# A change to a kernel

A Trainium2 kernel in raw Bass. Each change is traced through the code before it is run; then its result is given, and at the end why.

## The inputs

From the reference program:

~~~python
D_MODEL = 1024
BATCH = 1
SEQ = 1024
DEPTH = 1
DEC_BATCH = 8
DEC_SEQ = 1
PAST_LEN = 8192
PAGE_SIZE = 128
D_MIX = 2 * D_MODEL
D_LRU = D_MIX // 2
D_SSD = D_MIX - D_LRU
LRU_HEADS = 16
LRU_BS = D_LRU // LRU_HEADS
LRU_C = 8.0
SSD_HEAD_DIM = 64
SSD_HEADS = D_SSD // SSD_HEAD_DIM
SSD_GROUPS = 2
SSD_STATE = 128
SSD_CHUNK = 128
D_XBC = D_SSD + 2 * SSD_GROUPS * SSD_STATE
CONV_W = 4
D_FF = 256 * ((8 * D_MODEL // 3 + 255) // 256)
D_IN = 2 * D_LRU + D_SSD + D_XBC + SSD_HEADS
EPS = 1e-6
kernel_name = "hymba_rglru_ssd_macaron_step"
~~~

The reference program's inputs, by name, type and shape:

~~~text
x_prompt: float32 [1, 1024, 1024]
x_sample: float32 [8, 1, 1024]
state_lru_conv: float32 [1, 8, 3, 1024]
state_lru_h: float32 [1, 8, 1024]
state_ssd_conv: float32 [1, 8, 3, 1536]
state_ssd_h: float32 [1, 8, 16, 64, 128]
ffn1_norm: float32 [1, 1024]
ffn1_w_gate: float32 [1, 1024, 2816]
ffn1_w_up: float32 [1, 1024, 2816]
ffn1_w_down: float32 [1, 2816, 1024]
mix_norm: float32 [1, 1024]
w_in: float32 [1, 1024, 4624]
lru_conv_w: float32 [1, 4, 1024]
lru_conv_b: float32 [1, 1024]
lru_gate_a_w: float32 [1, 16, 64, 64]
lru_gate_a_b: float32 [1, 1024]
lru_gate_x_w: float32 [1, 16, 64, 64]
lru_gate_x_b: float32 [1, 1024]
lru_lambda: float32 [1, 1024]
lru_out_norm: float32 [1, 1024]
ssd_conv_w: float32 [1, 4, 1536]
ssd_conv_b: float32 [1, 1536]
ssd_dt_bias: float32 [1, 16]
ssd_a_log: float32 [1, 16]
ssd_d: float32 [1, 16]
ssd_norm: float32 [1, 1024]
w_out: float32 [1, 2048, 1024]
ffn2_norm: float32 [1, 1024]
ffn2_w_gate: float32 [1, 1024, 2816]
ffn2_w_up: float32 [1, 1024, 2816]
ffn2_w_down: float32 [1, 2816, 1024]
final_norm: float32 [1024]
~~~

## The kernel

This version passes the check below. Parts that the changes do not touch are left out, as marked.

~~~python
from contextlib import ExitStack
import concourse.bass as bass
from concourse import mybir
F32 = mybir.dt.float32
F32R = mybir.dt.float32r
ALU = mybir.AluOpType
ACT = mybir.ActivationFunctionType
AX_X = mybir.AxisListType.X
P = 128
PROMPT, DEC = 1024, 8
T = PROMPT + DEC
CHUNKS = 3
CH = T // CHUNKS
DM, DFF = 1024, 2816
KT = DM // P
FT = DFF // P
HEADS, HD, GROUPS, NST = 16, 64, 2, 128
GH = HEADS // GROUPS
QC = 128
NCH = PROMPT // QC
XT = 12
TAPS = 4
HIST = TAPS - 1
# ... lines 24 to 29 left out
HT, QT = T // 2, T // 4
NG = FT - 2
RING = 6
SMALL = 16 * 5
SQUARES = (0, 4, 1, 5, 6, 2, 3, 7)
# ... lines 35 to 42 stand in the diff
V_COLS = 7 * KT
PAR_TAP, PAR_BIAS, PAR_GA, PAR_GX, PAR_LAM, PAR_NEG = 0, 4, 5, 6, 7, 8
PARS = 9
CT = XT + KT
TOK = NCH + 1
# ... lines 48 to 50 left out
PIECES = [slice(0, 388), slice(388, 776), slice(776, T)]
# ... lines 52 to 56 left out
        self.sem, self.base = sem, base
    def past(self, n):
        return self.sem, self.base + n
class Plan:
    def __init__(self):
        self.units, self.at = {}, {}
        self.taken = [0, 0]
    def unit(self, name, src, nk):
        self.units[name] = (len(self.units), src, nk)
    def take(self, name, s):
        self.at[name] = (s, self.taken[s])
        self.taken[s] += 1
# ... lines 69 to 74 left out
def make_plan(d):
# ... lines 76 to 93 left out
        for b, (first, n) in enumerate(FFN_BLOCKS):
# ... lines 95 to 97 left out
        for b, (first, n) in enumerate(FFN_BLOCKS):
# ... lines 99 to 132 left out
    p.before_ffn2 = list(p.taken)
    ffn("2", 0)
    return p
def build(nc, ins, outs):
# ... lines 137 to 146 left out
    U, AT = plan.u, plan.at
    with ExitStack() as ctx:
# ... lines 149 to 158 left out
        def at(name, tile, shape, dt=F32, skip=0):
            return nc.alloc_sbuf_tensor_at(name, [P, *shape], dt, offset=base + tile * TB + 4 * skip)
        rstd = sb("rstd", [P, T])
# ... lines 162 to 172 left out
        dec_dt, dec_a = sb("dec_dt", [P, KT, DEC]), sb("dec_a", [P, KT, DEC])
        turned = sb("turned", [P, TOK])
        small = sb("small", [P, 3, DEC])
        dtw, pick = sb("dtw", [P, KT, 2 * HEADS], F32R), sb("pick", [P, HEADS])
        banks = ctx.enter_context(nc.psum_tensor("banks", [P, 8, 512], F32))
# ... lines 178 to 183 stand in the diff
        a_hi, a_lo = dtw[:, :, 0:HEADS], dtw[:, :, HEADS:2 * HEADS]
        f1 = Names()
        def ffn_tiles(f, tag, x, tt, bb, gate, up, raw, op, sums, stage, late):
            f.tag, f.x = tag, at(f"x{tag}", x, [KT, T])
            f.th = [at(f"mix{tag}_hi{k}", tt + 4 * k, [4, HT], F32R) for k in range(4)]
            f.tl = [at(f"mix{tag}_lo{k}", tt + 4 * k + 2, [4, HT], F32R) for k in range(4)]
            f.tf = [at(f"mix{tag}_{k}", tt + 4 * k + 2, [4, HT]) for k in range(4)]
            f.bh = [at(f"x{tag}_hi{k}", bb + 4 * (k % 4) + k // 4 * 2, [2, HT], F32R) for k in range(KT)]
            f.bl = [at(f"x{tag}_lo{k}", bb + 4 * (k % 4) + k // 4 * 2 + 1, [2, HT], F32R) for k in range(KT)]
            f.g = [[at(f"gate{tag}_{n}", tile, [T]) for n, tile in enumerate(two, 2 * i)] for i, two in enumerate(gate)]
            f.u = [at(f"up{tag}_{n}", tile, [T]) for n, tile in enumerate(up)]
            f.raw = [at(f"raw{tag}_{n}", tile, [KT * P]) for n, tile in enumerate(raw)] + w_raw
# ... lines 196 to 202 stand in the diff
            h += h[0:4] + late
            f.hh = [at(f"h{tag}_hi{j}", a, [T], F32R) for j, (a, b) in enumerate(h)]
            f.hl = [at(f"h{tag}_lo{j}", b, [T], F32R) for j, (a, b) in enumerate(h)]
        f1 = Names()
        ffn_tiles(f1, "1", Y + 4, R0, XB, ((Y + 14, Y + 7), (Y + 6, Y + 15)), (Y + 9, Y + 11), (Y + 4, Y + 8), (Y + 5, Y + 10), Y + 12,
                  (Y + 16, Y + 17), [(Y + 12, Y + 13), (Y + 14, Y + 15)])
        f1.tot = at("total1", Y + 15, [T])
        f1.c = [at(f"square1_{n}", Y + k, [T]) for n, k in enumerate((16, 12, 13))]
# ... lines 211 to 214 left out
        dt_w = at("dt_w", Y + 17, [KT, HEADS], skip=480)
        lam = at("lam", Y + 17, [4, KT], skip=608)
        hsmall = at("hist_part", Y + 17, [CT, DEC], skip=640)
# ... lines 218 to 222 left out
        soft = [at(f"soft{n}", Y + 4, [TOK * HEADS], skip=160 * n) for n in range(4)]
# ... lines 224 to 236 left out
        xdd = [at(f"xdd{g}", Y + 6, [GH, HD], skip=512 * g) for g in range(GROUPS)]
        ht = at("ht", Y + 7, [HEADS, HD])
        btok = at("btok", Y + 8, [GROUPS, P])
        cb = at("cb", Y + 8, [GROUPS, QC], skip=256)
        gates = at("gates", Y + 8, [P], skip=512)
        gates2 = at("gates2", Y + 8, [P], skip=768)
# ... lines 243 to 252 left out
        f2 = Names()
        ffn_tiles(f2, "2", XB + 4, R0, Y, ((XB + 1, XB + 2), (XB + 6, XB + 11)), (XB + 3, Y + 16), (XB + 9, XB + 10), (XB + 4, XB + 5), XB + 7,
                  (Y + 17, XB), [(R0, R0 + 2), (R0 + 4, R0 + 6)])
        f2.tot = at("total3", XB, [T])
        f2.c = f2.u
# ... lines 258 to 261 left out
        f1.g_at, f1.u_at = banks[:, 2:5, 0:CH], banks[:, 5:8, 0:CH]
        s = AT["os", KT - 1, 0][0]
        f1.n_at, f1.n_end = banks[:, 2:4, :], banks[:, 4, :]
        f2.n_at, f2.n_end = pair, banks[:, 2, :]
        f2.g_at, f2.u_at = (whole_set[:, :, 0:CH] for whole_set in (sets[s], sets[1 - s]))
# ... lines 267 to 276 left out
        def counted(name, total):
            one = sem(f"ffn_{name}")
            return Count(one, 0), Count(one, total)
        pairs = FT // 2
        f1.mix_ready, f2.mix_ready = counted("mixes_made", 4)
        f1.mix_hi, f2.mix_hi = counted("mixes_high", 4)
        f1.mix_lo, f2.mix_lo = counted("mixes_split", 8)
        f1.rooted, f2.rooted = counted("root_taken", 3)
        f1.taken, f2.taken = counted("plain_taken", 4)
        f1.t_first, f2.t_first = counted("mix_first", 4)
        f1.sums_ready, f2.sums_ready = counted("weight_sums", NG)
# ... lines 288 to 295 stand in the diff
        f1.h_stored, f2.h_stored = counted("hidden_stored", 32 * pairs)
        f1.hid_hi, f2.hid_hi = counted("hidden_high", FT)
        f1.hidden, f2.hidden = counted("hidden_split", FT)
        f1.raw_landed, f2.raw_landed = zip(*(counted(f"raw_landed{n}", 16 * (NG // 2 + 1)) for n in range(4)))
        f1.stage_landed, f2.stage_landed = zip(*(counted(f"stage_landed{n}", 16 * (FT - 4) // 2) for n in range(2)))
        for f in (f1, f2):
            f.stage_landed += tuple(Count(c.sem, c.base + 16 * NG // 2) for c in f.raw_landed)
# ... lines 303 to 343 left out
        def piece_bank(m, here):
            s = AT["d2", LAST, WHOLE - 1][0] ^ (m < 5)
            first = max(p.start for p in PIECES if p.start <= here.start)
            return sets[s][:, (m - WHOLE) % 3, here.start - first:here.stop - first]
        def sync(sp):
# ... lines 349 to 356 left out
            first = plan.units["g1", 0][1]
            second = plan.units["u1", 0][1]
            sp.dma_start(w_raw[0][:, 0:SIDE], first[:, 0:SIDE]).then_inc(half_landed[0], 16)
            x_tile(0)
            sp.dma_start(w_raw[1][:, 0:SIDE], second[:, 0:SIDE]).then_inc(half_landed[1], 16)
            for k in range(1, 3):
                x_tile(k)
            sp.dma_start(w_raw[0][:, SIDE:], first[:, SIDE:]).then_inc(landed[0], 16)
            x_tile(3)
            sp.dma_start(w_raw[1][:, SIDE:], second[:, SIDE:]).then_inc(landed[1], 16)
# ... lines 367 to 382 left out
            def store_hidden(f, i):
                sp.wait_ge(*f.h_ready.past(i + 1))
                for n in range(2):
                    sp.dma_start(d.hidden[:, 2 * i + n, :], f.u[n][:]).then_inc(f.h_stored.sem, 16)
# ... lines 387 to 391 left out
            def gate_up_groups(f, src):
                for q in range(2):
                    if q:
                        sp.wait_ge(split, U(("u" + f.tag, 1)) + 1)
                    elif f.tag == "1":
# ... lines 397 to 402 left out
                for q in range(2, NG):
# ... lines 404 to 408 left out
            def down(f, src):
                tag = f.tag
                sp.wait_ge(*f.h_stored.past(32 * (NG // 2 - 1)))
                for j in range(2):
                    load_hidden(f, j)
                store_hidden(f, NG // 2 - 1)
                sp.wait_ge(*f.sums_ready.past(NG))
                sp.wait_ge(*f.op_ready.past(7 * (NG - 1)))
# ... lines 417 to 428 left out
                sp.wait_ge(*f.done.past(NOPS))
                for m in ((1, 6) if tag == "1" else (0, 1)):
                    x_again(f, src, m)
                for j in range(2):
                    load_hidden(f, FFN_BLOCKS[1][0] + j)
# ... lines 434 to 440 stand in the diff
                    x_again(f, src, 2)
                store_hidden(f, NG // 2)
                if tag == "1":
                    x_again(f, src, 3)
                sp.wait_ge(*f.h_stored.past(32 * (NG // 2 + 1)))
# ... lines 446 to 456 left out
            def keep(m):
                s, n = AT["d1", LAST, m]
# ... lines 459 to 471 left out
            for q in range(XT):
# ... lines 473 to 480 left out
                if q == 7:
# ... lines 482 to 484 left out
                    for g in range(GROUPS):
                        for m, to in ((g, b_dec[g]), (2 + g, c_dec[g])):
                            sp.dma_start(to[:], d.bc[:, m, :].partition_broadcast(P)).then_inc(bc_landed, 16)
# ... lines 488 to 559 left out
        def gpsimd(pool):
# ... lines 561 to 581 left out
            for n, (s, done, part) in enumerate(((0, half_split, slice(0, SIDE)), (1, half_split, slice(0, SIDE)),
                                                 (0, split, slice(SIDE, KT * P)), (1, split, slice(SIDE, KT * P)))):
                pool.wait_ge(first_high_parts, n + 1)
                pool.tensor_tensor(w_lo[s][:, part], w_raw[s][:, part], w_hi[s][:, part].bitcast(F32),
                                   ALU.subtract).then_inc(done, 1)
# ... lines 587 to 593 left out
            def operand(f, q, name):
                o = number(q, name)
                src, to = source(f, q, name), f.op[o % RING]
                pool.wait_ge(*f.op_high.past(o + 1))
                pool.tensor_tensor(to[:, 1, :], src, to[:, 0, :].bitcast(F32), ALU.subtract).then_inc(f.op_ready.sem, 1)
            def ffn(f, skip=0):
# ... lines 600 to 606 left out
                for b, (first, n) in enumerate(FFN_BLOCKS):
                    for m in range(WHOLE if tag == "2" and b == LAST else KT):
                        if b == 0 and m < 2:
                            last = 2 * (m + 1) + 1
                            pool.wait_ge(*f.done.past(max(o for o in range(NOPS) if o % RING in (last - 1, last)) + 1))
# ... lines 612 to 635 left out
            def total(name, k, tot):
# ... lines 637 to 639 left out
                pool.tensor_tensor(tot[:], tot[:], sqn[:], ALU.add).then_inc(added[name], 1)
            for c in range(NCH):
# ... lines 642 to 644 left out
                skip = o_d()
# ... lines 646 to 673 left out
        def source(f, q, name):
            first, second = f.raw[2 * q % 4], f.raw[2 * q % 4 + 1]
# ... lines 676 to 679 left out
        def tensor(pe):
# ... lines 681 to 703 left out
            def sums(name, tot, adds):
# ... lines 705 to 709 left out
            def sums_ssd(g):
                out = bank_set(("sum", f"ssd{g}"))
                pe.wait_ge(t_split, g + 1)
                for part in (t_hi, t_lo[g]):
                    for c in range(CHUNKS):
                        end = pe.matmul(out[:, c, 0:CH], later_r[:], part[:, c * CH:(c + 1) * CH],
                                        start=(part is t_hi), stop=(part is not t_hi))
                end.then_inc(summed[f"ssd{g}"], 1)
            def plain(f, name, at, ready=None, hook=None):
# ... lines 719 to 721 left out
                for k in range(KT):
                    if hook and k == 4:
                        hook()
# ... lines 725 to 732 left out
            def norm_sum(f, name, adds):
                pe.wait_ge(*f.taken.past(3))
# ... lines 735 to 740 left out
            def norm_spread(f, name):
                pe.wait_ge(*f.rooted.past(2))
                for c in range(TOK):
                    rows = QC if c < NCH else DEC
                    to = f.n_at[:, c // 4, c % 4 * QC:c % 4 * QC + rows] if c < NCH else f.n_end[:, 0:rows]
                    end = pe.matmul(to,
# ... lines 747 to 749 left out
            def second_plain(f):
                name = "ffn" + f.tag
                pe.wait_ge(*f.taken.past(1))
                plain(f, ("g" + f.tag, 1), f.g_at)
                pe.wait_ge(*f.taken.past(2))
                plain(f, ("u" + f.tag, 1), f.u_at, hook=lambda: norm_sum(f, name, KT - 1))
                norm_spread(f, name)
            def group(f, q):
                def own(half, row):
                    return lambda k: (f.bh[4 * half + k][:, row, :], f.bl[4 * half + k][:, row, :])
                def mix(n):
# ... lines 761 to 779 stand in the diff
                    w = f.op[o % RING]
                    for k in range(4):
                        hi, lo = tokens[name](k)
                        for c in range(2):
# ... lines 784 to 790 stand in the diff
                    group(f, q)
# ... lines 792 to 798 stand in the diff
            for _ in range(13):
                pe.matmul(banks[:, 0, 0:P], ones[:], ones[:], start=True, stop=True)
            g, u = plan.u(("g1", 0)), plan.u(("u1", 0))
            gate, up = f1.g_at, f1.u_at
# ... lines 803 to 862 left out
            def dt_widen():
                pe.wait_ge(dt_ready, 1)
                for h in range(HEADS):
                    for n, row in enumerate((dt_tok, a_tok)):
                        to = h // 2 * 2 + n
# ... lines 868 to 886 left out
            def slot(c):
# ... lines 888 to 903 left out
                def seg(g):
# ... lines 905 to 912 left out
                    for n in range(2):
                        to, h = (set1 if g else pair)[:, n, :], g * GH + 4 * n
# ... lines 915 to 1016 left out
            for c, here in enumerate(PIECES):
                for m in range(WHOLE, KT):
                    if c == 0:
                        pe.wait_ge(split, U(("d2", LAST, m)) + 1)
                        if m in (WHOLE, 5):
                            n = AT["d2", LAST, WHOLE - 1][0] ^ (m < 5)
                            pe.wait_ge(set_free[n], plan.taken[n])
# ... lines 1024 to 1033 left out
        def scalar(act):
# ... lines 1035 to 1041 left out
            def root(name, to, scale):
                s, n = AT["sum", name]
                act.wait_ge(summed[name], 1)
                act.activation(cut(to[:]), whole(("sum", name)), ACT.Sqrt, bias=eps[:, 0:1], scale=scale).then_inc(set_free[s], 1)
            def take(name, to):
                s, n = AT[name]
                act.wait_ge(used, U(name) + 1)
                act.activation(cut(to[:]), whole(name), ACT.Copy).then_inc(set_free[s], 1)
            def first_operand(f, k, gain):
                scale = vecs[:, gain + k:gain + k + 1]
                return act.activation(f.bh[k][:], f.x[:, k, :].rearrange("p (a t) -> p a t", a=2), ACT.Copy, scale=scale)
            def mix_first(f, k, gain):
                act.activation(f.tf[k][:, 2, :], f.x[:, k, HT:T], ACT.Copy,
                               scale=vecs[:, gain + k:gain + k + 1]).then_inc(f.t_first.sem, 1)
            def mix_high(f, k):
                act.wait_ge(*f.mix_ready.past(k + 1))
                act.activation(f.th[k][:], f.tf[k][:], ACT.Copy).then_inc(f.mix_hi.sem, 1)
            def taken(f, name, at, to):
                act.wait_ge(used, U(name) + 1)
                act.activation(cut(to[:]), at, ACT.Copy).then_inc(f.taken.sem, 1)
            def norm_root(f, name):
                act.wait_ge(summed[name], 1)
                sums = f.n_at[:, 0, 0:TOK * HEADS].rearrange("p (c h) -> p c h", h=HEADS)
                act.activation(turned[:, 0:NCH], sums[:, 0:NCH, 0], ACT.Sqrt, bias=eps[:, 0:1], scale=1.0 / DM)
                act.activation(turned[0:DEC, NCH:TOK], sums[0:DEC, NCH:TOK, 0], ACT.Sqrt, bias=eps[0:DEC, 0:1],
                               scale=1.0 / DM).then_inc(f.rooted.sem, 1)
            def norm_spread(f, name):
                act.wait_ge(summed[name], 2)
                act.activation(halves(rstd[:, 0:PROMPT]), f.n_at, ACT.Copy)
                act.activation(rstd[:, PROMPT:T], f.n_end[:, 0:DEC], ACT.Copy).then_inc(f.rooted.sem, 1)
            def operand_high(f, o):
                q, name = o // 7, ORDER[o % 7]
                if o >= RING:
                    act.wait_ge(*f.done.past(o - RING + 1))
                elif o >= 2:
# ... lines 1077 to 1080 left out
                if name in ("p1", "p2"):
                    act.wait_ge(*f.raw_landed[2 * q % 4].past(16 * (q // 2 + 1)))
                if name == "p4":
                    act.wait_ge(*f.raw_landed[2 * q % 4 + 1].past(16 * (q // 2 + 1)))
                if name in ("p3", "p5", "p6", "p7"):
                    act.wait_ge(*f.sums_ready.past(q + 1))
                act.activation(f.op[o % RING][:, 0, :], source(f, q, name), ACT.Copy).then_inc(f.op_high.sem, 1)
            def second_pair(f):
                tag = f.tag
                taken(f, ("g" + tag, 1), f.g_at, f.g[0][1])
# ... lines 1091 to 1095 left out
                taken(f, ("u" + tag, 1), f.u_at, f.u[1])
                norm_spread(f, "ffn" + tag)
                for o in range(4, RING):
                    operand_high(f, o)
            def first_silu(f):
                act.wait_ge(*f.scaled.past(1))
                for tile in f.g[0]:
                    last = act.activation(tile[:], tile[:], ACT.Silu)
# ... lines 1104 to 1114 stand in the diff
                if j < 4:
                    act.wait_ge(*f.done.past(number(NG - 1, "p1") + 1))
                elif j < 8:
                    act.wait_ge(*f.done.past(number(NG - 1, "p5") + 1))
                elif j < 16:
                    act.wait_ge(*f.done.past(number(NG - 1, "p3" if j < 12 else "p4") + 1))
                elif j < 20:
# ... lines 1122 to 1133 stand in the diff
                        if q == 0:
                            first_silu(f)
                        if extra:
                            extra()
                        if q % 2:
                            act.wait_ge(*f.scaled.past(q + 1))
# ... lines 1140 to 1142 left out
            def groups_and_down(f, extra):
                for q in range(NG):
                    group(f, q, extra.get(q))
# ... lines 1146 to 1152 left out
            def first_weights(s, landing, part):
                act.wait_ge(landing, 16)
                act.activation(w_hi[s][:, part], w_raw[s][:, part], ACT.Copy).then_inc(first_high_parts, 1)
# ... lines 1156 to 1173 left out
            def second_weights(name):
# ... lines 1175 to 1177 left out
                act.activation(w_hi[u % 2][:], w_raw[u % 2][:], ACT.Copy).then_inc(first_high_parts, 1)
# ... lines 1179 to 1193 left out
            def prepare():
# ... lines 1195 to 1197 left out
                act.activation(lam[:, 1, :], lam[:, 1, :], ACT.Exp, scale=-1.0).then_inc(lam_exp, 1)
            groups_and_down(f1, {1: prepare})
            for m in range(KT):
                freed(("d1", LAST, m))
                act.activation(u_hi[:, m, :], f1.x[:, m, :], ACT.Copy, scale=vecs[:, V_MIX + m:V_MIX + m + 1]).then_inc(u_hi_done, 1)
                square("mix", m, f1.x[:, m, :], m1)
            root("mix", rstd, 1.0 / DM)
            def first_tap(q, raw, acc):
                act.activation(acc[:], raw[:], ACT.Identity,
                               scale=pars[:, q, HIST:HIST + 1], bias=pars[:, q, PAR_BIAS:PAR_BIAS + 1]).then_inc(tap0, 1)
                act.activation(tail[:, q, :], raw[:, PROMPT - HIST:T], ACT.Copy).then_inc(tails, 1)
# ... lines 1209 to 1214 left out
            def bc_copy():
                act.wait_ge(bc_turned, 1)
                act.activation(bc_rows[0:DEC, :], pair[0:DEC, 0, :], ACT.Copy).then_inc(bc_copied, 1)
            def decode_terms(t):
# ... lines 1219 to 1229 left out
                for b in range(DEC):
                    last = act.activation(upd[t % 2][:, b, :], b_dec[g][:, b, :], ACT.Copy, scale=dve_small[:, b:b + 1])
                last.then_inc(dec_terms, 1)
            for q in range(XT):
# ... lines 1234 to 1239 left out
                if q == 3:
                    act.wait_ge(dt_abs, 1)
                    act.activation(soft[0][:], soft[0][:], ACT.Exp, scale=-1.0).then_inc(dt_exp, 1)
# ... lines 1243 to 1249 left out
            def lru_gates(t):
# ... lines 1251 to 1260 left out
                for to, rows, at_rows, cols, bias in ((gate_a, h0, h0, 0, PAR_GA), (gate_x, h0, h1, 0, PAR_GX),
                                                      (gate_a, h1, h1, DEC, PAR_GA), (gate_x, h1, h0, DEC, PAR_GX)):
                    last = sigmoid(to[rows, PROMPT:T], set1[at_rows, 2, cols:cols + DEC], at_rows, bias)
                last.then_inc(gate_read, 1)
                for to, at_rows, bias in ((gate_a, h1, PAR_GA), (gate_x, h0, PAR_GX)):
                    last = sigmoid(halves(to[h1, 0:PROMPT]), pair[at_rows, 0:2, :], at_rows, bias)
                last.then_inc(gate_read, 1)
# ... lines 1268 to 1284 left out
            def seg_terms(c):
                act.wait_ge(seg_done, 2 * c)
                act.wait_ge(a_split, 1)
                for h in range(HEADS):
                    last = act.activation(segr_hi[:, h, :], tri[:], ACT.Copy, scale=a_hi[:, c, h:h + 1].bitcast(F32))
                last.then_inc(segr_ready, 1)
# ... lines 1291 to 1300 left out
            for c in range(NCH):
# ... lines 1302 to 1310 left out
                act.activation(btok[:], set1[:, 2, 0:2 * P].rearrange("p (g n) -> p g n", g=2), ACT.Copy).then_inc(b_read, 1)
# ... lines 1312 to 1332 left out
                if c < NCH - 1:
# ... lines 1334 to 1336 left out
                    act.activation(w_hi[u % 2][:], w_raw[u % 2][:], ACT.Copy).then_inc(lx_high, 1)
# ... lines 1338 to 1356 left out
            def lru_high(k):
                act.wait_ge(mixed_landed, 16 * KT)
                act.wait_ge(outputs_stored, 32)
                act.activation(l_hi[:, k, :], l_f32[:, k, :], ACT.Copy, scale=vecs[:, V_LRU + k:V_LRU + k + 1]).then_inc(l_hi_done, 1)
# ... lines 1361 to 1370 left out
            for k in range(KT):
                if k >= 6:
                    z_square(k)
                act.activation(s_hi[:, k, :], xbc[:, 4 + k, :], ACT.Copy, scale=vecs[:, V_SSD + k:V_SSD + k + 1]).then_inc(s_hi_done, 1)
            for g, t in enumerate((t0, t1)):
                act.wait_ge(added[f"ssd{g}"], 3)
                act.activation(t_hi[:], t[:], ACT.Copy).then_inc(t_hi_done, 1)
# ... lines 1378 to 1392 left out
            def piece_square(c, m):
# ... lines 1394 to 1400 left out
                to = f2.c[m % 2] if m else f2.tot
                for n, here in enumerate(ends(c, m)):
                    if m >= WHOLE:
                        act.wait_ge(piece_read, c * (KT - WHOLE) + m - WHOLE + 1 + n)
                    act.activation(to[:, here], f2.x[:, m, here], ACT.Square).then_inc(squared["final"], 1)
                if c < CHUNKS - 1 or m < KT - 2:
                    piece_gain(c, m)
            def piece_gain(c, m):
                here = PIECES[c]
                act.activation(f2.x[:, m, here], f2.x[:, m, here], ACT.Copy,
                               scale=vecs[:, V_FINAL + m:V_FINAL + m + 1]).then_inc(gained, 1)
            def piece_root(c):
                for n, here in enumerate(ends(c)):
                    act.wait_ge(summed["final"], c + 1 + n)
                    act.activation(rstd[:, here], pair[:, (c + n) % 2, 0:here.stop - here.start], ACT.Sqrt, bias=eps[:, 0:1],
                                   scale=1.0 / DM).then_inc(root_taken, 1)
# ... lines 1417 to 1424 left out
        def vector(dve):
            def add(name, k, f):
                dve.wait_ge(squared[name], k + 1)
                if k:
                    dve.drain()
                    dve.tensor_tensor(f.tot[:], f.tot[:], f.c[k % 2][:], ALU.add).then_inc(added[name], 1)
# ... lines 1431 to 1435 left out
            def scaled(name, to, by, read=None):
                s, n = AT[name]
                dve.wait_ge(used, U(name) + 1)
                return dve.tensor_tensor(cut(to), whole(name), cut(by[:]), ALU.mult).then_inc(set_free[s], 1)
            def low(lo, hi, x, gain, done, count, split_sem):
                dve.wait_ge(done, count)
                dve.scalar_tensor_tensor(lo, x, vecs[:, gain:gain + 1], hi.bitcast(F32), ALU.mult,
                                         ALU.subtract).then_inc(split_sem, 1)
            def norm_turned(f):
                dve.wait_ge(*f.rooted.past(1))
                dve.reciprocal(turned[:, 0:NCH], turned[:, 0:NCH])
                dve.reciprocal(turned[0:DEC, NCH:TOK], turned[0:DEC, NCH:TOK]).then_inc(f.rooted.sem, 1)
            def norm_ready(f):
                dve.wait_ge(*f.rooted.past(3))
            def first_low(f, k, gain, done, split_sem):
                dve.wait_ge(done, k + 1)
                dve.scalar_tensor_tensor(f.bl[k][:], halved(f.x[:, k, :]), vecs[:, gain + k:gain + k + 1],
                                         f.bh[k][:].bitcast(F32), ALU.mult, ALU.subtract).then_inc(split_sem, 1)
            def halved(x):
                return x.rearrange("p (c t) -> p c t", c=2)
            def mixes(f, k, gain):
                to = f.tf[k]
                g0, g1 = (vecs[:, gain + n:gain + n + 1] for n in (k, k + 4))
                dve.wait_ge(*f.t_first.past(k + 1))
                dve.scalar_tensor_tensor(to[:, 0, :], f.x[:, k, 0:HT], g0, to[:, 2, :], ALU.mult, ALU.subtract)
                dve.drain()
                dve.scalar_tensor_tensor(to[:, 1, :], f.x[:, k + 4, HT:T], g1, to[:, 0, :], ALU.mult, ALU.add)
                dve.scalar_tensor_tensor(to[:, 2, :], f.x[:, k + 4, HT:T], g1, to[:, 2, :], ALU.mult, ALU.subtract)
                dve.drain()
                dve.scalar_tensor_tensor(to[:, 3, :], f.x[:, k + 4, 0:HT], g1, to[:, 1, :], ALU.mult,
# ... lines 1466 to 1473 left out
            def weight_sums(f, q):
                first, second = f.raw[2 * q % 4], f.raw[2 * q % 4 + 1]
                a11, a12, a21, a22 = first[:, 0:512], first[:, 512:1024], second[:, 0:512], second[:, 512:1024]
# ... lines 1477 to 1487 left out
            def scale(tile):
                return dve.tensor_tensor(tile[:], tile[:], rstd[:], ALU.mult)
            def product(f, i, n):
                if n == 0:
                    dve.drain()
                    dve.wait_ge(*f.silu.past(i + 1))
                last = dve.tensor_tensor(f.u[n][:], f.g[i % 2][n][:], f.u[n][:], ALU.mult)
# ... lines 1495 to 1535 stand in the diff
                dve.tensor_tensor(f.hl[j][:], f.stage[n][:], f.hh[j][:].bitcast(F32), ALU.subtract).then_inc(f.hidden.sem, 1)
            def groups(f, extra):
                def opening():
                    dve.wait_ge(*f.taken.past(4))
                    norm_ready(f)
                    scale(f.g[0][0])
                first = {"p2": opening, "p6": lambda: scale(f.g[0][1]).then_inc(f.scaled.sem, 1),
                         "p5": lambda: (scale(f.u[0]), scale(f.u[1])), "p7": lambda: product(f, 0, 0),
                         "p3": lambda: (product(f, 0, 1), weight_sums(f, 1))}
                lows = {name: lambda j=j: hidden_low(f, j) for j, name in enumerate(("p2", "p6", "p5", "p7", "p3"))}
                def even(q):
                    return {"p2": lambda: product(f, q // 2, 0), "p6": lambda: product(f, q // 2, 1),
                            "p5": lambda: weight_sums(f, q + 1), "p7": extra.get(q)}
                def odd(q):
# ... lines 1550 to 1564 stand in the diff
                name = ("d" + f.tag, b, m)
                s, n = AT[name]
                if b == 0:
                    dve.wait_ge(x_landed[m], 32 if f.tag == "1" else 64)
                dve.wait_ge(used, U(name) + 1)
                tile = cut(f.x[:, m, :])
                dve.scalar_tensor_tensor(tile, whole(name), 0.5, tile, ALU.mult, ALU.add).then_inc(set_free[s], 1)
            def softplus_start(v, t, magnitude, exponent):
# ... lines 1573 to 1575 left out
                dve.tensor_scalar(t[1], t[0], 2.0, None, ALU.add)
# ... lines 1577 to 1584 left out
            def softplus_series(t, terms):
                for n in terms:
                    dve.drain()
                    dve.scalar_tensor_tensor(t[2], t[2], 1.0 / n, t[1], ALU.add, ALU.mult)
            def softplus_end(v, t):
                dve.drain()
                dve.scalar_tensor_tensor(t[2], t[2], 1.0, t[0], ALU.add, ALU.mult)
                dve.drain()
                dve.scalar_tensor_tensor(v, t[2], 2.0, v, ALU.mult, ALU.add)
# ... lines 1594 to 1606 left out
            def prepare_history():
                dve.wait_ge(small_landed, SMALL)
                for k in range(HIST):
                    to = hsmall if k else hist_sum
# ... lines 1611 to 1616 left out
            def prepare_steps():
# ... lines 1618 to 1624 left out
                for g in (2, 3):
                    dve.drain()
                    last = dve.tensor_tensor(pick[:], pick[:], ident[:, g * 2 * HEADS:(2 * g + 1) * HEADS], ALU.add)
                last.then_inc(dtw_split, 1)
# ... lines 1629 to 1642 left out
            for k in range(1, KT):
                dve.wait_ge(squared["ffn1"], k + 1)
                dve.drain()
                dve.tensor_tensor(f1.tot[:], f1.tot[:], f1.c[k % 3][:], ALU.add).then_inc(added["ffn1"], 1)
# ... lines 1647 to 1681 left out
            def decode(t):
# ... lines 1683 to 1686 left out
                add = upd[t % 2]
                dve.tensor_tensor(state[s][:], state[s][:], add[:], ALU.add).then_inc(state_new, 1)
# ... lines 1689 to 1693 left out
                dve.scalar_tensor_tensor(xd, xd, vecs[:, V_D + t:V_D + t + 1], small[:, 2, :],
                                         ALU.mult, ALU.add).then_inc(dec_y, 1)
# ... lines 1696 to 1752 left out
            def skip_and_state(c, g):
# ... lines 1754 to 1760 left out
                if c == 0:
# ... lines 1762 to 1764 left out
                    dve.tensor_tensor(y, y, diag.rearrange("p (t i) -> p t i", t=4), ALU.add).then_inc(y_done, 1)
                    return
                dve.wait_ge(e2_exp, c)
                part = e2[:, rows, :]
                dve.tensor_tensor(part, part, off.rearrange("p (t i) -> p t i", t=4), ALU.mult).then_inc(off_read, 1)
# ... lines 1770 to 1773 left out
                dve.tensor_tensor(ht[:, mine, :], ht[:, mine, :], carry.rearrange("p (h c) -> p h c", h=GH),
                                  ALU.add).then_inc(state_read, 1)
                dve.drain()
                dve.wait_ge(skip_ready, c + 1)
                dve.tensor_tensor(y, y, part, ALU.add).then_inc(y_done, 1)
# ... lines 1779 to 1790 left out
            def lru_power(t):
                dve.wait_ge(decays, t + 1)
                dve.scalar_tensor_tensor(sq[:], sq[:], 1.0, gate_a[:], ALU.add, ALU.mult).then_inc(power, 1)
# ... lines 1794 to 1798 left out
            def lru_scan(t):
                dve.drain()
                dve.tensor_tensor(decay[:, PROMPT:T], decay[:, PROMPT:T], gate_x[:, PROMPT:T], ALU.add)
                dve.tensor_tensor_scan(decay[:, 0:PROMPT], decay[:, 0:PROMPT], gate_x[:, 0:PROMPT], 0.0, ALU.mult,
                                       ALU.add).then_inc(scanned, 1)
# ... lines 1804 to 1807 left out
            def lru_total(k):
                dve.wait_ge(squared["lru"], k + 1)
                dve.tensor_tensor(tl[:], tl[:], sqn[:], ALU.add).then_inc(added["lru"], 1)
# ... lines 1811 to 1893 left out
            for m in range(KT):
                for g, (r, done) in enumerate(((t0, half_done), (t1, used))):
                    s, n = AT["os", m, g]
                    dve.wait_ge(done, m + 1 if g == 0 else U(("os", m)) + 1)
                    dve.drain()
                    dve.tensor_tensor(cut(rstd[:]), sets[s][:, 0:CHUNKS, 0:CH], cut(r[:]), ALU.mult).then_inc(set_free[s], 1)
                    dve.drain()
                    last = dve.tensor_tensor(f2.x[:, m, :], f2.x[:, m, :], rstd[:], ALU.add)
                last.then_inc(x3_wide, 1)
# ... lines 1903 to 1912 left out
            def piece_residual(c, m):
                for here in ends(c, m) if m >= WHOLE else ():
# ... lines 1915 to 1917 left out
                    dve.scalar_tensor_tensor(tile, piece_bank(m, here), 0.5, tile, ALU.mult, ALU.add).then_inc(piece_read, 1)
            def piece_add(c, m):
                here = PIECES[c]
                dve.wait_ge(squared["final"], c * KT + m + 1)
                if m:
                    dve.drain()
                    dve.tensor_tensor(f2.tot[:, here], f2.tot[:, here], f2.c[m % 2][:, here],
                                      ALU.add).then_inc(added["final"], 1)
# ... lines 1926 to 2042 left out
~~~

## The check

Each version is built for the chip and then run in the instruction-level simulator with its race detector on. The run must end, and the outputs must be finite and agree with the reference within bounds. A version can fail by a data race, a semaphore race, a deadlock, NaN or inf, wrong values, a read of memory that it has not written, or a refusal by the build. The simulator fills memory that was never written with NaN and refuses most reads of bytes that still belong to an earlier tile.

## Change 1, to the kernel above

~~~diff
--- before.py
+++ after.py
@@ -35,8 +35,9 @@
 ORDER = ("p1", "p2", "p6", "p5", "p7", "p3", "p4")
 def number(q, name):
     return 7 * q + ORDER.index(name)
+READS = ("c11", "c22", "c12", "c21")
 def read_number(q, name):
-    return 6 * q + ORDER.index(name)
+    return 4 * q + READS.index(name) + 1
 def stage_of(j):
     return (j % 6, j // 6) if j < 8 else (j % 2, 2 + (j - 8) // 2)
 V_FFN1, V_MIX, V_FFN2, V_FINAL, V_LRU, V_SSD, V_D = (KT * n for n in range(7))
@@ -178,6 +179,10 @@
         set0, set1, pair = banks[:, 0:3, :], banks[:, 3:6, :], banks[:, 6:8, :]
         sets = (set0, set1)
         twos = [banks[:, n:n + 2, 0:QT] for n in (0, 2, 4, 6)]
+        def main_bank(q):
+            return twos[3 if q % 2 else 0]
+        def result_tiles(f, q):
+            return f.u if q % 2 else f.g[(q // 2 + 1) % 2]
         def whole(name):
             return sets[AT[name][0]][:, 0:CHUNKS, 0:CH]
         later_r = sb("later_r", [P, P], F32R)
@@ -196,7 +201,6 @@
             f.op = [at(f"w{tag}_{n}", tile, [2, 512], F32R) for n, tile in enumerate(op)]
             f.op += [w[:].rearrange("p (a n) -> p a n", a=2) for w in (w_hi[0], w_lo[0], w_hi[1], w_lo[1])]
             f.s = [at(f"w_sum{tag}_{n}", sums, [512], skip=512 * n) for n in range(3)]
-            f.p = at(f"part{tag}", sums, [HT], skip=3 * 512)
             f.stage = [at(f"stage{tag}_{n}", tile, [T]) for n, tile in enumerate(stage + raw + gate[1])]
             h = [(bb + 4 * k, bb + 4 * k + 1) for k in range(4)] + [(tt + 4 * k, tt + 4 * k + 2) for k in range(4)]
             h += [(bb + 4 * k + 2, bb + 4 * k + 3) for k in range(4)] + [(tt + 4 * k + 1, tt + 4 * k + 3) for k in range(4)]
@@ -288,8 +292,8 @@
         f1.op_high, f2.op_high = counted("operand_high", 7 * NG)
         f1.op_ready, f2.op_ready = counted("operand_split", 7 * NG)
         f1.done, f2.done = counted("products", 7 * NG)
-        f1.copied, f2.copied = counted("parts_copied", NG)
-        f1.ev, f2.ev = counted("products_read", 6 * NG)
+        f1.copied, f2.copied = counted("parts_copied", 3 * NG)
+        f1.ev, f2.ev = counted("results_read", 4 * NG)
         f1.scaled, f2.scaled = counted("scaled", NG + 1)
         f1.silu, f2.silu = counted("silu_taken", pairs)
         f1.h_ready, f2.h_ready = counted("hidden_ready", pairs)
@@ -434,7 +438,6 @@
                 if tag == "2":
                     x_again(f, src, 5)
                     x_again(f, src, 6)
-                    sp.wait_ge(*f.ev.past(6 * NG))
                     x_again(f, src, 3)
                     x_again(f, src, 4)
                 else:
@@ -761,19 +764,34 @@
                     return lambda k: (f.th[k][:, n, :], f.tl[k][:, n, :])
                 tokens = {"p1": own(0, 0), "p2": own(1, 0), "p3": own(1, 1), "p4": mix(3), "p5": mix(0), "p6": mix(1),
                           "p7": mix(2)}
+                first, second, third = main_bank(q), twos[1], twos[2]
+                to = {"p1": first, "p2": second, "p6": first, "p5": third, "p7": first, "p3": third, "p4": first}
                 for n, name in enumerate(ORDER):
                     o = 7 * q + n
-                    out = twos[o % 4]
-                    if o >= 4:
-                        before, m = divmod(o - 4, 7)
-                        if m == 0:
-                            pe.wait_ge(*f.copied.past(before + 1))
+                    out = to[name]
+                    opens = name in ("p1", "p2", "p5")
+                    if name == "p1" and q >= 2:
+                        pe.wait_ge(*f.ev.past(read_number(q - 2, "c21")))
+                    if name == "p2":
+                        if q:
+                            pe.wait_ge(*f.ev.past(read_number(q - 1, "c11")))
                         else:
-                            pe.wait_ge(*f.ev.past(read_number(before, ORDER[m])))
-                    elif o == 1:
-                        pe.wait_ge(*f.rooted.past(3))
-                    if o == (2 if f.tag == "1" else 1):
-                        pe.wait_ge(*f.taken.past(4))
+                            pe.wait_ge(*f.rooted.past(3))
+                            if f.tag == "2":
+                                pe.wait_ge(*f.taken.past(4))
+                    if name == "p6":
+                        pe.wait_ge(*f.copied.past(3 * q + 1))
+                    if name == "p5":
+                        if q:
+                            pe.wait_ge(*f.ev.past(read_number(q - 1, "c12")))
+                        else:
+                            pe.wait_ge(*f.taken.past(4))
+                    if name == "p7":
+                        pe.wait_ge(*f.copied.past(3 * q + 2))
+                    if name == "p3":
+                        pe.wait_ge(*f.copied.past(3 * q + 3))
+                    if name == "p4":
+                        pe.wait_ge(*f.ev.past(read_number(q, "c22")))
                     if o in (number(0, "p6"), number(0, "p7")):
                         pe.wait_ge(*f.mix_lo.past(4 if name == "p6" else 8))
                     pe.wait_ge(*f.op_ready.past(o + 1))
@@ -784,7 +802,8 @@
                             cols = slice(c * QT, (c + 1) * QT)
                             for i, (part, x) in enumerate(((1, hi), (0, hi), (0, lo))):
                                 end = pe.matmul(out[:, c, :], w[:, part, k * P:(k + 1) * P], x[:, cols],
-                                                start=(k == 0 and i == 0), stop=(k == 3 and i == 2))
+                                                start=(opens and k == 0 and i == 0), stop=(k == 3 and i == 2),
+                                                skip_group_check=not opens)
                     end.then_inc(f.done.sem, 1)
             def ffn(f):
                 for q in range(NG):
@@ -792,7 +811,7 @@
                 for b, (first, n) in enumerate(FFN_BLOCKS):
                     for m in range(WHOLE if f.tag == "2" and b == LAST else KT):
                         if b == 0 and m < 2:
-                            pe.wait_ge(*f.ev.past(read_number(NG - 1, "p7" if (f.tag, m) == ("2", 0) else "p3")))
+                            pe.wait_ge(*f.ev.past(read_number(NG - 1, "c12" if AT["d" + f.tag, 0, m][0] else "c11")))
                         products(("d" + f.tag, b, m), f.hh[first:first + n], f.hl[first:first + n],
                                  ready=f.hidden.sem if m == 0 else None, base=f.hidden.base + first)
             pe.wait_ge(cleared, 1)
@@ -1104,11 +1123,17 @@
                 last.then_inc(f.silu.sem, 1)
             def halved(x):
                 return x.rearrange("p (c t) -> p c t", c=2)
-            def part(f, q):
-                act.wait_ge(*f.done.past(7 * q + 1))
-                if q:
-                    act.wait_ge(*f.ev.past(6 * q - 1))
-                act.activation(halved(f.p[:]), twos[7 * q % 4], ACT.Copy).then_inc(f.copied.sem, 1)
+            def part(f, q, name):
+                first, second = result_tiles(f, q)
+                bank, to = {"p1": (main_bank(q), first[:, 0:HT]), "p6": (main_bank(q), first[:, HT:T]),
+                            "p5": (twos[2], second[:, HT:T])}[name]
+                if name == "p1":
+                    if q % 2:
+                        act.wait_ge(*f.h_stored.past(32 * (q // 2 + 1)))
+                    elif q:
+                        act.wait_ge(*f.h_ready.past(q // 2))
+                act.wait_ge(*f.done.past(number(q, name) + 1))
+                act.activation(halved(to), bank, ACT.Copy).then_inc(f.copied.sem, 1)
             def hidden_high(f, j):
                 n, turn = stage_of(j)
                 act.wait_ge(*f.stage_landed[n].past(16 * (turn + 1)))
@@ -1122,12 +1147,13 @@
                     act.wait_ge(used, U(("d" + f.tag, 0, KT - 1)) + 1)
                 elif f.tag == "1":
                     act.wait_ge(*f.op_ready.past(NOPS))
-                    act.wait_ge(*f.ev.past(6 * NG))
+                    act.wait_ge(*f.ev.past(4 * NG))
                     act.wait_ge(*f.h_ready.past(NG // 2 + 1))
                 act.activation(f.hh[j][:], f.stage[n][:], ACT.Copy).then_inc(f.hid_hi.sem, 1)
             def group(f, q, extra=None):
-                part(f, q)
                 for n in range(7):
+                    if n in (0, 2, 3):
+                        part(f, q, ORDER[n])
                     if 7 * q + n + RING < NOPS:
                         operand_high(f, 7 * q + n + RING)
                     if n == 2:
@@ -1495,41 +1521,34 @@
                 if n:
                     last.then_inc(f.h_ready.sem, 1)
             def corners(f, q, between):
-                last = q == NG - 1
-                dst = f.u if q % 2 else f.g[(q // 2 + 1) % 2]
-                c11, c12, c21 = dst[0][:, 0:HT], dst[0][:, HT:T], dst[1][:, 0:HT]
-                c22, part = dst[1][:, HT:T], f.p[:]
-                def join(name, a, to, second=None):
-                    o = number(q, name)
-                    dve.wait_ge(*f.done.past(o + 1))
+                first, second = result_tiles(f, q)
+                def join(tile, bank, copy, name):
+                    dve.wait_ge(*f.copied.past(3 * q + copy))
+                    dve.wait_ge(*f.done.past(number(q, name) + 1))
+                    dve.tensor_tensor(halved(tile), bank, halved(tile), ALU.add).then_inc(f.ev.sem, 1)
+                def hook(*names):
+                    for name in names:
+                        if between.get(name):
+                            between[name]()
+                join(first[:, 0:HT], twos[1], 1, "p2")
+                hook("p2", "p6", "p5")
+                join(second[:, HT:T], main_bank(q), 3, "p7")
+                hook("p7")
+                join(first[:, HT:T], twos[2], 2, "p3")
+                hook("p3")
+                if q < NG - 1:
                     dve.drain()
-                    end = dve.tensor_tensor(halved(to), twos[o % 4], halved(a), ALU.add)
-                    if second:
-                        end = dve.tensor_tensor(halved(second[1]), twos[o % 4], halved(second[0]), ALU.add)
-                    end.then_inc(f.ev.sem, 1)
-                    if between.get(name):
-                        between[name]()
-                if q % 2:
-                    dve.wait_ge(*f.h_stored.past(32 * (q // 2 + 1)))
-                dve.wait_ge(*f.copied.past(q + 1))
-                join("p2", part, c11)
-                join("p6", part, c21)
-                join("p5", c21, part)
-                join("p7", part, c22, (c21, c21))
-                join("p3", part, c12)
-                dve.drain()
-                if not last:
-                    dve.tensor_tensor(dst[0][:], dst[0][:], rstd[:], ALU.mult)
-                return lambda: join("p4", c21, c21)
-            def last_corner(f, q, finish):
-                dst = f.u if q % 2 else f.g[(q // 2 + 1) % 2]
-                finish()
+                    scale(first)
+            def last_corner(f, q):
+                first, second = result_tiles(f, q)
+                dve.wait_ge(*f.done.past(number(q, "p4") + 1))
+                dve.tensor_tensor(halved(second[:, 0:HT]), main_bank(q), halved(rstd[:, 0:HT]), ALU.mult).then_inc(f.ev.sem, 1)
                 if q == NG - 1:
                     for j in range(5, 8):
                         hidden_low(f, j)
-                    scale(dst[0])
-                dve.drain()
-                scale(dst[1]).then_inc(f.scaled.sem, 1)
+                    scale(first)
+                dve.drain()
+                dve.tensor_tensor(second[:, HT:T], second[:, HT:T], rstd[:, HT:T], ALU.mult).then_inc(f.scaled.sem, 1)
             def hidden_low(f, j):
                 n, _ = stage_of(j)
                 dve.wait_ge(*f.hid_hi.past(j + 1))
@@ -1550,15 +1569,15 @@
                     return {"p6": lambda: weight_sums(f, q + 1), "p5": extra.get(q)}
                 for q in range(NG):
                     if q:
-                        last_corner(f, q - 1, finish)
+                        last_corner(f, q - 1)
                     if q == NG - 1:
                         between = lows
                     elif q == 0:
                         between = first
                     else:
                         between = odd(q) if q % 2 else even(q)
-                    finish = corners(f, q, between)
-                last_corner(f, NG - 1, finish)
+                    corners(f, q, between)
+                last_corner(f, NG - 1)
                 for n in range(2):
                     product(f, NG // 2, n)
             def residual(f, b, m):
~~~

### Trace

1. The hunks in order:
 - `read_number` becomes `4q + index + 1`.
 - `main_bank` and `result_tiles` are new.
 - `f.p` is dropped.
 - `copied` grows to 3·NG = 60 and `ev` becomes 4·NG = 80.
 - SP loses the `ev.past(6 * NG)` wait before x tiles 3 and 4.
 - PE `group` sums products in PSUM, with new waits.
 - The waits that open the down products change.
 - ACT `part` copies p1, p6 and p5 into result tiles.
 - `hidden_high` takes the new `ev` total.
 - DVE `corners` and `last_corner` are rewritten, and the `finish` closure goes.

2. Arithmetic. Main holds p1, then p1+p6, then p1+p6+p7, then all four with p4. The third bank pair holds p5, then p5+p3. The joins give c11 = p2 + copy(p1), c22 = main + copy(p5), c12 = (p5+p3) + copy(p1+p6), and c21 = main after p4. The old joins give the same sums: c21 was p1+p6+p7+p4, c22 was p1+p6+p5+p7, and c12 was p1+p6+p5+p3.

3. Do the non-opening matmuls add? `start=(opens and k == 0 and i == 0)` holds once per bank c for p1, p2 and p5. The Trainium skill's PSUM page says a matmul without the first flag adds where the written bit is set, and that ScalarE and VectorE accesses leave the bits alone. Each pair is two whole banks holding one group, so no other start clears it. p6, p7, p4 and p3 address the same 258 columns, whose bits are set. `skip_group_check` is set on these non-opening matmuls.

4. Are bank reuses ordered?
 - p6 waits for copied 3q+1, p7 for 3q+2, p3 for 3q+3, and p4 for c22.
 - ACT increments `copied` in the order p1, p6, p5, which matches.
 - DVE increments `ev` in the order c11, c22, c12, then c21 in the next trip.
 - At q=2, p1 waits for c21 of q=0, count 4. At q=1, p2 waits for count 1 and p5 for count 3. At q=19, p1 waits for c21 of 17, count 72.
 - Each wait covers the last reader of that pair.

5. First use. For f1, p2 on banks 2–3 waits for `rooted` 3 and p5 on banks 4–5 waits for `taken` 4. q=1 p1 on banks 6–7 is later on PE. For f2, p2 waits for both. p1 on banks 0–1 has the same opening condition as before.

6. Down products. Set 0 is banks 0–2: q=18 main, plus bank 2 of the second pair. c11 of q=19 (count 77) follows c21 of q=18 (76). Set 1 is banks 3–5: c12 (79) follows c11 and both copies out of the third pair. The last main, banks 6–7, lies in neither set.

7. ACT now writes result tiles that DVE wrote first before. Odd q waits for `h_stored` 32(q//2+1): 32 at q=1, 320 at q=19, so both `f.u` tiles have been stored. Even q≥2 waits for `h_ready` q//2: at q=2 product 0 has finished with `f.g[0]`; at q=18 the count is 9, and product 8 used `f.g[0]`. At q=0 the target `g[1][0]` is x tile 2, which DVE `mixes` reads. `mix_high` waits for `mix_ready`, but its call on ACT is left out; the printed `group` body shows none, so nothing printed shows a race there.

8. Does a cycle form at q=0? ACT does part p1, then part p6, then `first_silu` waiting for `scaled` 1. DVE gives that in the p6 hook after c11, which needs copied 1 and p2. Part p5 follows, PE runs p3, and the p3 hook gives `sums_ready` 2, which ACT's operand 9 needs. Operands 0 to 5 were made earlier, and operand 6 at n=0. At q=2, `even` needs silu 2, which group 1 issues. At q=19, lows 0–2 precede c22; their `hidden_high` waits only for p1 of 19 and stage loads, none of which depends on p4. No cycle appears.

9. SP's removed wait. `f.p` lay at float 1536 past the sums tile, in x tile 4. Without `f.p`, only `f.s` remains in tiles 3 and 4. Its operand readers finish before the products that use them, and SP has already waited for `done.past(NOPS)`. That removal closes.

10. VectorE hazards against itself. The Trainium skill's VectorE page says its pipeline flush does not make a same-engine read after write safe, and that a semaphore, or one intervening op in its measurement, removes the stale read. The code puts `dve.drain()` before such reads. In `corners`, the old drain after the p3 join was unconditional; now it reads:
 `if q < NG - 1:` / `dve.drain()` / `scale(first)`.
 For q=0..18 the c12 write to `first[:, HT:T]` is drained before `scale(first)`. In `last_corner`, c22 in `second[:, HT:T]` is drained before its scaling.

11. At q=19 the sequence is: c12 join writes `f.u[0][:, HT:T]`; `hidden_low(4)`; c21 join; `hidden_low` 5, 6, 7; `scale(first)`, which reads and rewrites `f.u[0]`. No drain stands between; the drain of `last_corner` follows `scale(first)`. Does some wait close it?
 - c12 increments `ev` to 79.
 - `done` for p4 follows PE's wait for c22, count 78, not 79.
 - `hid_hi` 5 to 8 come from ACT `hidden_high(4..7)`, which wait for stage loads and p5. Only the later tag-1 branch, past j=19, waits for `ev` 80.
 - `hidden_low` holds a wait and a subtract, with no drain.
 
 No printed wait carries c12's completion back to DVE. The pair is a read after write on one engine, ordered only by issue.

12. Would intervening operations count as order? On silicon one op is measured to suffice, so values are likely right. A detector that accepts only completion events would still report it. Whether this one does is not settled by the printed lines, yet the kernel drains even across waits, as in `piece_add`, which suggests it does.

13. Weighing. Sums, counters, banks and cycles close. The one unclosed access is `scale(first)` of the last group after the undrained c12 join, met on every schedule in f1 first. The forecast is a data race there, with a pass as the real alternative if program order with operations between is accepted.

Verdict before the run: it fails with a data race (chance of passing: 42 in 100).

### Result

The version failed with a data race.

~~~text
RaceCondition: Single-core race (core 0)
READ(up1_0_82) without proper synchronization with prior op WRITE(up1_0_82) which is DVE instruction #295, but this READ is only synchronized with DVE instructions through #293.
Prior Instruction I-21148 : DVE TensorTensor wait:S[ffn_products]>=139 out=[dt.float32@up1_0_82_set+516:[[1032, 128], [1, 516]]] in=[dt.float32@banks_set+2048:[[4096, 128], [512, 2], [1, 258]], dt.float32@up1_0_82_set+516:[[1032, 128], [1, 516]]] op=AluOpType.add  update:S[ffn_results_read]++1
Current Instruction I-21159 : DVE TensorTensor out=[dt.float32@up1_0_82_set:[[1032, 128], [1, 1032]]] in=[dt.float32@up1_0_82_set:[[1032, 128], [1, 1032]], dt.float32@rstd_set:[[1032, 128], [1, 1032]]] op=AluOpType.mult 
~~~

## Trying a fix

Step 11 found this fault. The prior write, DVE #295, waits for `ffn_products` 139 = 7·19+5+1, the c12 join of q=19. The current read is `scale(first)` over all 1032 columns of `up1_0`, synchronized only through #293. A drain must stand directly before that scale.

~~~diff
--- before.py
+++ after.py
@@ -1547,4 +1547,5 @@
                     for j in range(5, 8):
                         hidden_low(f, j)
+                    dve.drain()
                     scale(first)
                 dve.drain()
~~~

The drain completes the c12 join before `scale(first)` reads `f.u[0]`, in both blocks, since `last_corner` is shared. It adds no semaphore increment and waits for no other engine, so no count moves and no cycle forms. The later drain still orders the second tile. The remaining risk is a fault in the first down products or in the second block, where the result tiles, bank entry and removed SP wait have not been exercised. Chance of passing: 82 in 100.

The patched version passed the check.

The run confirms that one drain ends the report and that none follows in either block; the patched version was not run on a chip. The patch cures the fault and keeps the change whole. "Must stand directly before that scale" is too strict: any place after the c12 join and before the scale would do, as the old drain's place shows. No other printed place needs mending.

## Why change 1 failed

The rule comes from the message: program order on DVE is no synchronization. The old `corners` drained after the p3 join in every group, and so protected `scale(dst[0])` in `last_corner`.

The Trainium skill's VectorE page calls a same-engine read after write unsafe back to back, but measures that one intervening DVE op removes the stale read. Five stand here, so by that measurement a chip would likely read the new values. That is an observation and no guarantee of order, and neither version was run on a chip; the drain supplies the order that the checker asks for.

The trace in hindsight. The forecast was right, and step 11 decided it. Recomputed: 72, 77, 78, 79, 320 and the float offset 1536. One detail is false: step 6 speaks of both copies out of the third pair, but ACT copies that pair once, for p5; its conclusion holds, since c12 is the last read of that pair. Step 12's open doubt is settled by the message: operations between, without a drain or a wait, do not satisfy the detector. Step 7's doubt about q=0 on ACT rested on left-out lines; the patched version keeps that code, so this check raises nothing there. Step 11's "past j=19" follows from the printed `elif j < 20:` ahead of the tag-1 branch, though only j 4 to 7 matter to the pair. Step 12's inference from `piece_add` was a guess that held.

To carry over. When a rewrite makes a DVE drain conditional, follow the excluded trip to the next DVE read of the tile and ask which drain or semaphore carries the write's completion; operations in between do not count for this detector.
